# A change to a kernel

A Trainium2 kernel in raw Bass. Each change is traced through the code before it is run; then its result is given, and at the end why.

## The inputs

From the reference program:

~~~python
D_MODEL = 1024
BATCH = 1
SEQ = 256
DEPTH = 1
GRID_W = 64
CTX_LEN = 256
NORM_EPS = 1e-6
ROPE_BASE = 10000.0
MASK_VALUE = -1e30
DA_HEADS = 4
DA_HEAD_DIM = 64
Q_BLOCK = 128
WA_HEADS = 8
WA_KV_HEADS = 2
WA_GROUP = WA_HEADS // WA_KV_HEADS
WA_HEAD_DIM = 64
WINDOW = 128
BAND_BLOCK = WINDOW
QA_COLS = DA_HEADS * 2 * DA_HEAD_DIM
KA_COLS = DA_HEADS * 2 * DA_HEAD_DIM
VA_COLS = DA_HEADS * 2 * DA_HEAD_DIM
QB_COLS = WA_HEADS * WA_HEAD_DIM
KB_COLS = WA_KV_HEADS * WA_HEAD_DIM
VB_COLS = WA_KV_HEADS * WA_HEAD_DIM
IN_COLS = QA_COLS + KA_COLS + VA_COLS + QB_COLS + KB_COLS + VB_COLS
SPLIT_POINTS = [QA_COLS, QA_COLS + KA_COLS, QA_COLS + KA_COLS + VA_COLS,
                QA_COLS + KA_COLS + VA_COLS + QB_COLS,
                QA_COLS + KA_COLS + VA_COLS + QB_COLS + KB_COLS]
DA_OUT = DA_HEADS * 2 * DA_HEAD_DIM
WA_OUT = WA_HEADS * WA_HEAD_DIM
MIX_WIDTH = DA_OUT + WA_OUT
N_EXPERTS = 32
TOP_K = 4
D_EXPERT = 1024
SWIGLU_LIMIT = 7.0
MOBA_HEADS = 8
def setup_inputs(seed=0):
    out = dict(first_inputs(seed))
    for name, value in second_inputs(seed + 1).items():
        if name != "x":
            out[name + "_2"] = value
    return out
def setup_inputs(seed=0):
    import zlib
    import numpy as np
    out = dict(_drawn_inputs(seed))
    spreads = {}
    factors = {'norm1_g': 2.961,
     'lam_k1': 8.0,
     'lam_q2': 8.0,
     'sink': 64.0,
     'b_router': 3.815,
     'b_gate_up': 8.0,
     'b_down': 22.104,
     'norm_mem_2': 3.091,
     'ffn_conv_b_2': 3.446,
     'subln_g': 3.0,
     'swa_sinks_2': 4.478}
    for name, (base, spread) in spreads.items():
        noise = np.random.default_rng([zlib.crc32(name.encode()), seed]).standard_normal(out[name].shape)
        drawn = base * np.exp(spread * noise) if base else spread * noise
        out[name] = __import__('jax').numpy.asarray(drawn.astype(out[name].dtype))
    for name, factor in factors.items():
        out[name] = (out[name] * factor).astype(out[name].dtype)
    return out
~~~

## The kernel

This version passes the check below. Parts that the changes do not touch are left out, as marked.

~~~python
from contextlib import ExitStack
import numpy as np
# ... lines 3 to 8 stand in the diff
ACT = mybir.ActivationFunctionType
AX = mybir.AxisListType
P = 128
D = 1024
KC = D // P
T = 256
TT = T // P
GRID_W = 64
EPS = 1e-6
HD = 64
# ... lines 19 to 22 left out
N_EXPERTS = 32
# ... lines 24 to 27 left out
FFN = 2816
FC = FFN // P
SWIGLU_LIMIT = 7.0
SWIGLU_ALPHA = 1.702
# ... lines 32 to 37 stand in the diff
         ("mix_pre", 8), ("mix_post", 8), ("ffn_pre", 8), ("ffn_post", 8), ("mem_g", 8), ("subln", 1),
         ("conv_w", 132), ("conv_b", 44), ("cvec", 16), ("w_router", 256), ("lam", 256), ("sink", 8),
# ... lines 40 to 45 left out
AT_X = 0
# ... lines 47 to 56 left out
AT_G, AT_LIN, AT_SIGM, AT_U, AT_A, AT_AT, AT_Y = 16384, 16896, 17408, 17920, 18432, 18944, 19456
AT_PICK, AT_GT, AT_LAM = 19968, 20224, 23040
# ... lines 59 to 69 stand in the diff
    with ctx:
        def sb(name, shape, dt=F32):
# ... lines 72 to 80 stand in the diff
        scale2 = sb("scale2", [P, KC])
        csig = sb("csig", [P, 16])
        lamv = sb("lamv", [P, 4])
# ... lines 84 to 89 left out
        rsum = sb("rsum", [P, 2, 2])
# ... lines 91 to 105 left out
        most_i = sb("most_i", [P, 1], I32)
        ps = ctx.enter_context(nc.psum_tensor("ps", [P, 8, 512], F32))
        bias_rows = nc.dram_tensor("bias_rows", [16, 512], F32)
# ... lines 109 to 119 stand in the diff
                return v.rearrange("p (a b c) -> p a b c", a=shape[0], b=shape[1])
            return v
        def slot(u, a):
            return ring[:, u % RING, :].rearrange("p (a n) -> p a n", a=a)
        ident = col("ident")
        cos, sin = col("cos"), col("sin")
        xT = buf(AT_X, KC, T)
# ... lines 127 to 148 left out
        sq_m = buf(AT_PT + 1536, 2, T)
        sq2, sq3, sq4 = buf(AT_SQ2, 2, T), buf(AT_SQ3, 2, T), buf(AT_SQ4, 2, T)
        h, k_me, v_me = buf(AT_H, KC, T), buf(AT_KME, 4, T), buf(AT_VME, TT, 512)
# ... lines 152 to 163 stand in the diff
        small_in, x_in, ctx_in, bucket_in = sem("small_in"), sem("x_in"), sem("ctx_in"), sem("bucket_in")
        slot_full = [sem(f"slot_full{i}") for i in range(RING)]
        ada_mm, moe_units, more_units = sem("ada_mm"), sem("moe_units"), sem("more_units")
# ... lines 167 to 187 left out
        tm_mm, tm_set = sem("tm_mm"), sem("tm_set")
# ... lines 189 to 203 stand in the diff
                self.s_ready, self.sel_ready = sem(pre + "s_ready"), sem(pre + "sel_ready")
# ... lines 205 to 223 left out
        first = [blocks(w_mod, 512 * u, 512) for u in range(4)]
# ... lines 225 to 229 left out
        first += [blocks(w_mod, 512 * u, 512) for u in range(4, 12)]
        U_OUT = len(first)
        first += [blocks(w_out, 512 * u, 512) for u in range(2)]
# ... lines 233 to 257 stand in the diff
        COPIED = [i for i, (n, _) in enumerate(JOBS) if n[0] in "kv"]
# ... lines 259 to 274 left out
        def turn(kind, a, c=0):
# ... lines 276 to 279 left out
        KV_JOBS = (("k", 0, U_KV, 0), ("v", 0, U_KV + 1, 1), ("v", 1, U_KV + 1, 0), ("k", 1, U_KV2, 6))
        def kv_at(a):
# ... lines 282 to 293 stand in the diff
        NORM1, NORM_MEM, NORM2, NORM_FINAL, NORM_PRE, NORM_POST, NORM_FFN, NORM_LAST = range(8)
        def chain(engine, done):
            count = [0]
            def link(ins):
                count[0] += 1
                ins.then_inc(done, 1)
                engine.wait_ge(done, count[0])
            return link
        block = ctx.enter_context(nc.Block())
        freed = [(ada_mm, n + 1) for n in range(4)]
# ... lines 304 to 313 stand in the diff
                if u >= RING:
                    sp.wait_ge(*freed[u - RING])
                sp.dma_start(dst, src).then_inc(slot_full[u % RING], 16)
            gu_rows = w_gu.rearrange("e (k p) n -> e p k n", p=P)
            dn_rows = w_dn.rearrange("e (k p) n -> e p k n", p=P)
            def expert_unit(e, q):
                if q < 4:
                    return slot(U_MOE + q, 2), gu_rows[e, :, 2 * q:2 * q + 2, :]
                return slot(U_MOE + q, 4), dn_rows[e, :, 4 * (q - 4):4 * (q - 4) + 4, :]
            sp.dma_start(xT, io["xT"]).then_inc(x_in, 16)
# ... lines 324 to 330 stand in the diff
                for q in range(UNITS_EXPERT):
                    sp.wait_ge(moe_units, e * UNITS_EXPERT + (q + 1 - RING))
                    sp.dma_start(*expert_unit(e, q)).then_inc(slot_full[(U_MOE + q) % RING], 16)
            sp.wait_ge(most_set, 1)
            count = sp.value_load(most_i[0:1, 0:1], min_val=0, max_val=T)
            with sp.If(count > SLOTS):
                sp.wait_ge(moe_units, UNITS_EXPERT * N_EXPERTS)
                with sp.Fori(0, ROUNDS_MORE) as r:
                    with sp.Fori(0, N_EXPERTS) as e:
                        sp.wait_ge(more_units, r * (UNITS_EXPERT * N_EXPERTS) + e * UNITS_EXPERT + 1)
                        for q in range(UNITS_EXPERT):
# ... lines 342 to 348 stand in the diff
            sp.wait_ge(o_out, 16 * KC)
        def bias_loads(engine, group, landed):
            for qt in range(TT):
                keys, at = P * (qt + 1), P * qt
                for quad in range(4):
                    q_last = P * qt + 32 * quad + 31
                    src = bass.AP(bias_rows, 512 * 8 * group + T - 1 - q_last, [[1, 32], [512, 8], [1, keys]])
                    engine.dma_start(bias[32 * quad:32 * quad + 32, :, at:at + keys], src).then_inc(landed, 16)
# ... lines 357 to 366 left out
        def _(pe):
            def mm(out_, lhsT, rhs, start, stop, **kw):
                return nc.tensor.matmul(out_, lhsT, rhs, start=start, stop=stop, **kw)
# ... lines 370 to 373 left out
            def sum_squares(norm, src, bank, width, k0=0, k1=KC):
                for k in range(k0, k1):
                    pe.wait_ge(sq_set, KC * norm + k + 1)
                    mm(ps[:, bank, 0:width], ones[:], src[:, k % 2, :], k == 0, k == KC - 1).then_inc(sq_used, 1)
# ... lines 378 to 593 left out
            def round_pe(S, r, first):
# ... lines 595 to 614 left out
                with pe.Fori(0, N_EXPERTS // 2) as i:
                    for j in range(2):
# ... lines 617 to 621 left out
                        for n in range(2):
                            for half in range(2):
                                at = 1024 * half + 512 * n
                                mm(ps[SLOTS * half:SLOTS * half + SLOTS, n, :], esel, b_gu[:, at:at + 512], True, False)
                        for q in range(4):
# ... lines 627 to 629 left out
                            for kk in range(2):
                                k = 2 * q + kk
                                for n in range(2):
                                    for half in range(2):
                                        at = 1024 * half + 512 * n
# ... lines 635 to 676 left out
            with if_more(pe):
# ... lines 678 to 712 stand in the diff
            for n in range(C_EARLY):
                project_c(n)
            def scores_c(a):
# ... lines 716 to 722 stand in the diff
                for c in range(heads):
                    half = slice(HD * c, HD * c + HD)
# ... lines 725 to 732 left out
            def turn_c(a):
                kind, j, qt, keys, heads = step_c(a)
                if a >= 1:
                    pe.wait_ge(c_pts, a)
                pe.wait_ge(c_p, a + 1)
                nk = keys // P
# ... lines 739 to 745 stand in the diff
                nk = keys // P
# ... lines 747 to 769 left out
            pe.wait_ge(c_pvs, N_C)
# ... lines 771 to 779 stand in the diff
                    m = 2 * i + c
                    for k in range(4):
                        last = mm(ps[:, n % 2, T * c:T * c + T], w[:, k, P * m:P * m + P], oT[b][:, k, :],
# ... lines 783 to 845 stand in the diff
            A = nc.scalar.activation
            tables = [0]
            def load_table(func):
                at = tables[0]
# ... lines 850 to 896 left out
            def copy_job(n):
# ... lines 898 to 901 left out
                if name in ("ka", "kb"):
                    dst = ka if name == "ka" else kb
# ... lines 904 to 997 left out
            def round_act(S, r):
# ... lines 999 to 1006 left out
                with act.Fori(0, N_EXPERTS // 2) as i:
                    for j in range(2):
# ... lines 1009 to 1017 left out
                        A(aT_e, ps[:, 2, :].rearrange("p (a b) -> p a b", a=4), ACT.Copy).then_inc(S.at_ready, 1)
                        act.wait_ge(S.units, (r * N_EXPERTS + e) * UNITS_EXPERT + (UNITS_EXPERT + S.units0))
                        A(y_e, ps[:, 3, :], ACT.Copy).then_inc(S.y_ready, 1)
                act.wait_ge(S.round_done, r + 1)
            round_act(MAIN, 0)
            act.wait_ge(most_set, 1)
            with act.If(act.value_load(most_i[0:1, 0:1], min_val=0, max_val=T) > SLOTS):
# ... lines 1025 to 1044 stand in the diff
                act.wait_ge(x2_pre, k + 1)
                square(NORM_FINAL, k, sq2[:, k % 2], xT[:, k])
            root(NORM_FINAL)
# ... lines 1048 to 1057 stand in the diff
                    kind, j, qt, keys, heads = step_c(s)
                    nk = keys // P
                    act.wait_ge(c_pt, s + 1)
                    if s >= 2:
                        act.wait_ge(c_pv, s - 1)
                    A(pT_c[s % 2][:, 0:heads, 0:nk, :],
                      ps[:, 2, 0:P * heads * nk].rearrange("p (a b c) -> p a b c", a=heads, b=nk),
                      ACT.Copy).then_inc(c_pts, 1)
                if a < N_C:
                    kind, j, qt, keys, heads = step_c(a)
# ... lines 1068 to 1074 stand in the diff
                          scale=MEM_SCALE if kind == 2 else 1.0, accum_out=esum[:, b, c:c + 1]).then_inc(c_exp, 1)
                    if kind == 1:
                        for c in range(heads):
                            A(esink[:, b, c:c + 1], col("swa_sink")[:, 2 * j + c:2 * j + c + 1], ACT.Exp,
# ... lines 1079 to 1116 stand in the diff
                    act.wait_ge(y_mm, m // 2 + 1)
                square(NORM_LAST, m, sq4[:, m % 2], ps[:, 4 + m // 2, T * (m % 2):T * (m % 2) + T])
            root(NORM_LAST)
        @block.vector
        def _(dve):
# ... lines 1122 to 1138 left out
            V.tensor_scalar(shuf, ps[:, 7, :], 1.0 / D, EPS, ALU.mult, ALU.add).then_inc(ms_set, 1)
            dve.wait_ge(root_set, 1)
            link(V.reciprocal(r1, rope1))
            for k in range(KC):
                V.tensor_tensor(hx[:, k, 0:T], xT[:, k], r1[:, 0:T], ALU.mult)
# ... lines 1144 to 1152 stand in the diff
                return V.scalar_tensor_tensor(dst, src, g, rinv, ALU.mult, ALU.mult)
            def ada_columns(n, bank):
# ... lines 1155 to 1173 left out
            def rope(n):
# ... lines 1175 to 1178 left out
                if name in ("qa", "qb"):
                    w, dst = 2 * T, (qa if name == "qa" else qb)[:, 2 * i:2 * i + 2]
                else:
                    w, dst = T, (ka if name == "ka" else kb)[:, i:i + 1, 0:T]
# ... lines 1183 to 1350 left out
            for m in range(KC):
                V.scalar_tensor_tensor(xT[:, m], ps[:, 4 + m // 2, T * (m % 2):T * (m % 2) + T], modcol[:, 40 + m, 0:1],
                                       xT[:, m], ALU.mult, ALU.add).then_inc(x2_pre, 1)
# ... lines 1354 to 1362 stand in the diff
                banks = ps[:, 4 + 2 * b:4 + 2 * b + heads, 0:keys]
# ... lines 1364 to 1376 left out
                V.tensor_scalar(negm[:, b, 0:heads], mx[:, b, 0:heads], -MEM_SCALE if kind == 2 else -1.0, None,
                                ALU.mult).then_inc(c_max, 1)
            def normalise_c(s):
                kind, j, qt, keys, heads = step_c(s)
# ... lines 1381 to 1383 left out
                if kind == 1:
                    dve.wait_ge(c_sink, 2 * (s - 7))
# ... lines 1386 to 1401 stand in the diff
                chunks = slice(2 * i, 2 * i + 2)
                dve.wait_ge(br_mm, n + 1)
                src = ps[:, n % 2, :].rearrange("p (a b) -> p a b", a=2)
                if b == 0:
                    V.scalar_tensor_tensor(merged[:, chunks], gate[b][:, chunks], 1.0, src, ALU.add,
                                           ALU.mult).then_inc(br_used, 1)
                else:
                    V.scalar_tensor_tensor(part[n % 2], gate[b][:, chunks], 1.0, src, ALU.add,
                                           ALU.mult).then_inc(br_used, 1)
                    dve.wait_ge(br_used, n + 1)
# ... lines 1412 to 1430 stand in the diff
                    for tap, late in ((1, 1), (0, 2)):
                        for c in range(2):
                            ch = FC * two + 2 * n + c
                            src = ps[:, 2 * (n % 2) + two, T * c:T * c + T]
                            if tap:
                                dve.wait_ge(tap2_set, 4 * n + 2 * two + 2)
                            last = V.scalar_tensor_tensor(u[:, c, late:T], src[:, 0:T - late],
                                                          col("conv_w")[:, 44 * tap + ch:44 * tap + ch + 1], u[:, c, late:T],
                                                          ALU.mult, ALU.add)
                        if tap:
# ... lines 1441 to 1449 stand in the diff
                if k < KC:
                    times(y[:, k], ps[:, 4 + k // 2, T * (k % 2):T * (k % 2) + T],
                          col("ffn_post")[:, k:k + 1]).then_inc(y_set, 1)
                if k >= 1:
                    dve.wait_ge(y_set, k)
                    V.tensor_tensor(xT[:, k - 1], xT[:, k - 1], y[:, k - 1], ALU.add).then_inc(o_set, 1)
# ... lines 1456 to 1461 left out
def shape_constants():
    f = np.float32
    p = np.arange(P)
    tok = np.arange(T)
# ... lines 1466 to 1479 left out
    half = NUM_BUCKETS // 2
# ... lines 1481 to 1494 left out
    for name, src in (("b_mod", "b_mod"), ("norm1_g", "norm1_g"), ("norm2_g", "norm2_g"), ("final_g", "final_g"),
                      ("mix_pre", "norm_mix_pre_2"), ("mix_post", "norm_mix_post_2"), ("ffn_pre", "norm_ffn_pre_2"),
                      ("ffn_post", "norm_ffn_post_2"), ("mem_g", "norm_mem_2"), ("subln", "subln_g"),
                      ("conv_w", "ffn_conv_w_2"), ("conv_b", "ffn_conv_b_2")):
# ... lines 1499 to 1502 left out
    for name, src in (("sink", "sink"), ("swa_sink", "swa_sinks_2"), ("b_router", "b_router")):
# ... lines 1504 to 1524 left out
~~~

## The check

Each version is built for the chip and then run in the instruction-level simulator with its race detector on. The run must end, and the outputs must be finite and agree with the reference within bounds. A version can fail by a data race, a semaphore race, a deadlock, NaN or inf, wrong values, a read of memory that it has not written, or a refusal by the build. The simulator fills memory that was never written with NaN and refuses most reads of bytes that still belong to an earlier tile. The race detector takes semaphore waits and drains, with what follows from them, as order. Queue order serves between TensorE's matmuls and transposes, except in the row-tile case below; on another engine it does not order a compute instruction's write after an earlier compute instruction's read, whatever the distance. It also counts as data races, when nothing orders them, two engines on one PSUM bank and 32-partition quadrant, reads included; two matmuls from different row tiles of one tiling mode into one bank and quadrant; and two Pool instructions in which different Q7 cores both read or both write the same 16 partitions, the cores being counted from each operand's start partition. A wait on an engine's compute instruction covers its earlier compute instructions. Most reads of SBUF or PSUM bytes last written under another tensor's name are refused, padding included.

## Change 1, to the kernel above

~~~diff
--- before.py
+++ after.py
@@ -3,6 +3,7 @@
 import concourse.bass as bass
 from concourse import mybir
 F32 = mybir.dt.float32
+F32R = mybir.dt.float32r
 I32 = mybir.dt.int32
 U32 = mybir.dt.uint32
 ALU = mybir.AluOpType
@@ -32,6 +33,9 @@
 NUM_BUCKETS = 32
 RING = 6
 SLOT = 4096
+RING2 = RING - 1
+PART = 1024
+HI_PARTS = SLOT // PART
 UNITS_EXPERT = 6
 SMALL = [("ident", 128), ("tri", 128), ("cos", T), ("sin", T), ("wmask", 2 * P), ("iota_slot", 128),
          ("iota_expert", 32), ("b_mod", 48), ("norm1_g", 8), ("norm2_g", 8), ("final_g", 8),
@@ -59,11 +63,10 @@
 AT_SQ2 = 24320
 AT_H, AT_QMB, AT_KMB = 2048, 6144, 7168
 AT_VMB, AT_VSW, AT_KSW, AT_QSW, AT_QME = 13312, 14336, 14592, 15104, 16128
-AT_S2, AT_E2, AT_P2, AT_PT2, AT_OMB = 17152, 18176, 19200, 20224, 21248
-AT_OSW, AT_OME = 6144, 7168
+AT_S2, AT_E2, AT_PT2, AT_HI = 17152, 18176, 19200, 20224
 AT_GMB, AT_GSW, AT_GME = 8192, 22272, 10240
-AT_MERGED, AT_MIX, AT_SQ3 = 13312, 15360, 17408
-AT_FT, AT_UB, AT_GELU, AT_SQ4 = 4096, 9728, 11776, 12288
+AT_MERGED, AT_MIX, AT_SQ3 = 4096, 15360, 17408
+AT_FT, AT_UB, AT_GELU, AT_SQ4, AT_FHI = 4096, 9728, 11776, 12288, 13312
 ARENA = 25088
 def build(nc, io, out):
     ctx = ExitStack()
@@ -72,9 +75,13 @@
             return ctx.enter_context(nc.sbuf_tensor(name, shape, dt))
         def sem(name):
             return ctx.enter_context(nc.semaphore(name))
-        ring = sb("ring", [P, RING, SLOT])
+        with nc.sbuf_tensor("ring", [P, RING, SLOT], F32) as ring:
+            pass
+        ring_r = sb("ring_r", [P, RING, SLOT], F32R)
+        with nc.sbuf_tensor("arena", [P, ARENA], F32) as arena:
+            pass
+        arena_r = sb("arena_r", [P, ARENA], F32R)
         small = sb("small", [P, SMALL_N])
-        arena = sb("arena", [P, ARENA])
         ones = sb("ones", [P, P])
         modcol = sb("modcol", [P, 48, 2])
         scale1 = sb("scale1", [P, KC, 2])
@@ -109,11 +116,11 @@
         def col(name):
             at, width = SMALL_AT[name]
             return small[:, at:at + width]
-        def buf(at, *shape):
+        def buf(at, *shape, of=arena):
             n = 1
             for s in shape:
                 n *= s
-            v = arena[:, at:at + n]
+            v = of[:, at:at + n]
             if len(shape) == 2:
                 return v.rearrange("p (a b) -> p a b", a=shape[0])
             if len(shape) == 3:
@@ -152,12 +159,15 @@
         q_mb, k_mb, v_mb = buf(AT_QMB, 4, T), buf(AT_KMB, 4, T), buf(AT_VMB, TT, 512)
         q_sw, k_sw, v_sw = buf(AT_QSW, 4, T), buf(AT_KSW, 2, T), buf(AT_VSW, TT, P)
         q_me = buf(AT_QME, 4, T)
-        s_c, e_c, p_c = buf(AT_S2, 2, 2, T), buf(AT_E2, 2, 2, T), buf(AT_P2, 2, 2, T)
+        s_c, e_c = buf(AT_S2, 2, 2, T), buf(AT_E2, 2, 2, T)
         pT_c = [buf(AT_PT2 + 512 * b, 2, 2, P) for b in range(2)]
-        oT = [buf(AT_OMB, 4, T), buf(AT_OSW, 4, T), buf(AT_OME, 4, T)]
+        oT = [q_mb, q_sw, q_me]
         gate = [buf(AT_GMB, KC, T), buf(AT_GSW, KC, T), buf(AT_GME, KC, T)]
         merged, mix = buf(AT_MERGED, KC, T), buf(AT_MIX, KC, T)
         fT = buf(AT_FT, FC, T)
+        x_hi, h_lo = buf(AT_HI, KC, T, of=arena_r), buf(AT_H, KC, T, of=arena_r)
+        merged_lo = buf(AT_MERGED, KC, T, of=arena_r)
+        f_hi, f_lo = buf(AT_FHI, FC, T, of=arena_r), buf(AT_FT, FC, T, of=arena_r)
         u_gate = [buf(AT_UB + 1024 * b, 2, T) for b in range(2)]
         u_val = [buf(AT_UB + 1024 * b + 512, 2, T) for b in range(2)]
         gelu = buf(AT_GELU, 2, T)
@@ -189,15 +199,18 @@
         rank_mm, rank_set, most_set = sem("rank_mm"), sem("rank_set"), sem("most_set")
         gt_mm, gt_set, mem_set = sem("gt_mm"), sem("gt_set"), sem("mem_set")
         x2_pre, x2_set, h_set = sem("x2_pre"), sem("x2_set"), sem("h_set")
-        c_mm, c_act = sem("c_mm"), sem("c_act")
+        w_hi_set, w_lo_set, part_mm, c_act = sem("w_hi_set"), sem("w_lo_set"), sem("part_mm"), sem("c_act")
+        h_hi_set, h_lo_set = sem("h_hi_set"), sem("h_lo_set")
+        mg_hi_set, mg_lo_set, f_hi_set, f_lo_set = (sem("mg_hi_set"), sem("mg_lo_set"), sem("f_hi_set"),
+                                                    sem("f_lo_set"))
         kv_mm, kv_act = sem("kv_mm"), sem("kv_act")
         c_sc, c_max, c_exp, c_sink, c_p = sem("c_sc"), sem("c_max"), sem("c_exp"), sem("c_sink"), sem("c_p")
         c_pt, c_pts, c_pv, c_pvs = sem("c_pt"), sem("c_pts"), sem("c_pv"), sem("c_pvs")
         br_mm, br_used, mg_set = sem("br_mm"), sem("br_used"), sem("mg_set")
-        mix_mm, mix_set, x3_set, h2_set = sem("mix_mm"), sem("mix_set"), sem("x3_set"), sem("h2_set")
-        up_mm, tap2_set, conv_set, gelu_set, f_set = (sem("up_mm"), sem("tap2_set"), sem("conv_set"),
+        mix_set, x3_set = sem("mix_set"), sem("x3_set")
+        tap2_set, conv_set, gelu_set, f_set = (sem("tap2_set"), sem("conv_set"),
                                                       sem("gelu_set"), sem("f_set"))
-        dn_mm, y_mm, y_set, o_set, o_out = sem("dn_mm"), sem("y_mm"), sem("y_set"), sem("o_set"), sem("o_out")
+        y_mm, y_set, o_set, o_out = sem("y_mm"), sem("y_set"), sem("o_set"), sem("o_out")
         class MoeSems:
             def __init__(self, pre):
                 self.gather_mm, self.x_ready = sem(pre + "gather_mm"), sem(pre + "x_ready")
@@ -233,25 +246,27 @@
         U_KV2 = len(first)
         first += [blocks(w_kv, 256, 256)]
         U_MOE = len(first)
-        U_C = U_MOE + UNITS_EXPERT * N_EXPERTS
-        V_IN = U_C
+        V_IN = 0
         second = [blocks(w_in2, 512 * u, 512) for u in range(4)] + [blocks(w_in2, 2048, 256)]
         second += [blocks(w_in2, 2304 + 512 * u, 512) for u in range(7)]
-        V_BR = U_C + len(second)
+        V_BR = len(second)
         second += [rows(io[n][0], 0, 4) for n in ("w_branch_moba_2", "w_branch_swa_2", "w_branch_mem_2")]
-        V_OUT = U_C + len(second)
+        V_OUT = len(second)
         second += [blocks(w_out2, 512 * u, 512) for u in range(2)]
-        V_UP = U_C + len(second)
+        V_UP = len(second)
         second += [blocks(w_up, 512 * u, 512) for u in range(FC // 2)]
-        V_DN = U_C + len(second)
+        V_DN = len(second)
         second += [rows(w_down2, 4 * u, min(4, FC - 4 * u)) for u in range((FC + 3) // 4)]
-        def unit_dst(u, src):
+        def unit_dst(index, src):
             n = 1
             for s in src.shape[1:]:
                 n *= s
-            return ring[:, u % RING, 0:n].rearrange("p (k n) -> p k n", k=src.shape[1])
+            return ring[:, index, 0:n].rearrange("p (k n) -> p k n", k=src.shape[1])
         def filled(u):
             return 16 * (u // RING + 1)
+        def filled_c(c):
+            before = len(range(c % RING2, U_MOE + UNITS_EXPERT * N_EXPERTS, RING))
+            return 16 * (before + c // RING2 + 1)
         JOBS = ([("qa", 0), ("qa", 1)] + [("ka", i) for i in range(4)] + [("va", i) for i in range(4)]
                 + [("qb", 0), ("qb", 1), ("kb", 0), ("kb", 1), ("vb", 0)])
         ROPED = [i for i, (n, _) in enumerate(JOBS) if n[0] in "qk"]
@@ -282,12 +297,34 @@
             return a - KV_STEP if KV_STEP <= a < ADA_STEP else None
         def ada_at(a):
             return 4 + a - ADA_STEP if ADA_STEP <= a < ADA_STEP + 8 else None
-        C_JOBS = ([("qmb", 0), ("qmb", 1), ("kmb", 0), ("kmb", 1),
-                   ("vmb", 0), ("vmb", 1), ("qsw", 0), ("qsw", 1), ("ksw", 0), ("vsw", 0), ("qme", 0), ("qme", 1)]
-                  + [("gate", i) for i in range(12)])
+        C_JOBS = ([("qmb", 0), ("qmb", 1), ("kmb", 0), ("kmb", 1), ("vmb", 0), ("vmb", 1), ("qsw", 0), ("qsw", 1),
+                   ("kvsw", 0), ("qme", 0), ("qme", 1)] + [("gate", i) for i in range(12)])
         C_EARLY, N_C = 6, 24
         def c_filler(a):
-            return C_EARLY + a if a < 14 else (C_EARLY + a - 2 if 16 <= a < 20 else None)
+            return C_EARLY + a if a < 13 else (C_EARLY + a - 3 if 16 <= a < 20 else None)
+        C_UNIT = {"qmb": 0, "kmb": 1, "vmb": 2, "qsw": 3, "kvsw": 4, "qme": 5}
+        PARTS = []
+        for name, i in C_JOBS:
+            u = V_IN + (C_UNIT[name] if name != "gate" else 6 + i // 2)
+            PARTS += [(u, 2 * P if name == "kvsw" else 512, 2 * (i % 2) + c) for c in range(2)]
+        J_OUT = len(PARTS) // 2
+        PARTS += [(V_OUT + m // 4, 512, m % 4) for m in range(KC)]
+        J_UP = len(PARTS) // 2
+        PARTS += [(V_UP + n, 512, m) for n in range(FC // 2) for m in range(4)]
+        J_DN = len(PARTS) // 2
+        PARTS += [(V_DN + f // 4, None, f % 4) for f in range(FC)]
+        N_JOBS = len(PARTS) // 2
+        def part_of(n, of):
+            c, width, i = PARTS[n]
+            v = of[:, c % RING2, :]
+            if width is None:
+                return v[:, PART * i:PART * i + PART].rearrange("p (k n) -> p k n", k=KC)
+            return v[:, 0:KC * width].rearrange("p (k n) -> p k n", k=KC)[:, :, P * i:P * i + P]
+        def part_hi(n):
+            at = PART * (n % HI_PARTS)
+            return ring_r[:, RING2, at:at + PART].rearrange("p (k n) -> p k n", k=KC)
+        def done(j):
+            return 2 * j + 2
         def step_c(a):
             kind, j, qt = a // 8, a % 8 // 2, a % 2
             return kind, j, qt, (T if kind == 2 else P * (qt + 1)), (1 if kind == 2 else 2)
@@ -304,10 +341,9 @@
         freed += [(proj_mm, 2), (proj_mm, 6), (proj_mm, 10), (proj_mm, 12), (proj_mm, 15)]
         freed += [(kv_mm, 1), (kv_mm, 3)]
         freed += [(ada_mm, n + 1) for n in range(4, 12)] + [(out_mm, 2), (out_mm, 4), (kv_mm, 4)]
-        freed += [(moe_units, n + 1) for n in range(UNITS_EXPERT * N_EXPERTS)]
-        freed += [(c_mm, 2 * n + 2) for n in range(12)]
-        freed += [(br_mm, 4 * n + 4) for n in range(3)] + [(mix_mm, 2), (mix_mm, 4)]
-        freed += [(up_mm, 2 * n + 2) for n in range(FC // 2)] + [(dn_mm, n + 1) for n in range((FC + 3) // 4)]
+        freed_c = [(br_mm, 4 * (c - V_BR) + 4) if V_BR <= c < V_OUT
+                   else (part_mm, 1 + max(n for n, part in enumerate(PARTS) if part[0] == c))
+                   for c in range(len(second))]
         @block.sync
         def _(sp):
             def load(u, dst, src):
@@ -324,7 +360,7 @@
             sp.dma_start(hx[:, :, T:2 * T], io["ctxT"]).then_inc(ctx_in, 16)
             sp.dma_start(memT, io["memT"]).then_inc(mem_in, 16)
             for u, src in enumerate(first):
-                load(u, unit_dst(u, src), src)
+                load(u, unit_dst(u % RING, src), src)
             for q in range(UNITS_EXPERT):
                 load(U_MOE + q, *expert_unit(0, q))
             with sp.Fori(1, N_EXPERTS) as e:
@@ -342,7 +378,12 @@
                             sp.dma_start(*expert_unit(e, q)).then_inc(more_full[(U_MOE + q) % RING], 16)
                 sp.wait_ge(more_units, ROUNDS_MORE * UNITS_EXPERT * N_EXPERTS + 1)
             for c, src in enumerate(second):
-                load(U_C + c, unit_dst(U_C + c, src), src)
+                at = c % RING2
+                if c < RING2:
+                    sp.wait_ge(moe_units, UNITS_EXPERT * (N_EXPERTS - 1) + (at - U_MOE) % RING + 1)
+                else:
+                    sp.wait_ge(*freed_c[c - RING2])
+                sp.dma_start(unit_dst(at, src), src).then_inc(slot_full[at], 16)
             for k in range(KC):
                 sp.wait_ge(o_set, k + 1)
                 sp.dma_start(out[:, k, :], xT[:, k, :]).then_inc(o_out, 16)
@@ -678,35 +719,41 @@
                 pe.sem_inc(more_units, 1)
                 with pe.Fori(0, ROUNDS_MORE) as r:
                     round_pe(MORE, r, None)
-            C_UNIT = {"qmb": (V_IN, 0), "kmb": (V_IN + 1, 0), "vmb": (V_IN + 2, 0),
-                      "qsw": (V_IN + 3, 0), "ksw": (V_IN + 4, 0), "vsw": (V_IN + 4, P), "qme": (V_IN + 5, 0)}
-            def project_c(n):
-                name, i = C_JOBS[n]
-                u, c0 = C_UNIT[name] if name != "gate" else (V_IN + 6 + i // 2, 0)
-                m0 = 2 * (i % 2)
-                w = ring[:, u % RING, 0:2048].rearrange("p (k n) -> p k n", k=KC) if u == V_IN + 4 else slot(u, KC)
-                pe.wait_ge(slot_full[u % RING], filled(u))
-                if n >= 2:
-                    pe.wait_ge(c_act, n - 1)
-                src = h
+            def split_product(o, hi, lo, x_hi_, x_lo_, first, last):
+                mm(o, hi, x_hi_, first, False, skip_group_check=True)
+                mm(o, hi, x_lo_, False, False, skip_group_check=True)
+                return mm(o, lo, x_hi_, False, last, skip_group_check=True)
+            def columns(n, o, hi, lo):
+                w_hi, w_lo = part_hi(n), part_of(n, ring_r)
+                pe.wait_ge(w_lo_set, n + 1)
+                for k in range(KC):
+                    if n == 0:
+                        pe.wait_ge(h_lo_set, k + 1)
+                    if n == 2 * J_UP:
+                        pe.wait_ge(h_lo_set, KC + k + 1)
+                    last = split_product(o, w_hi[:, k, :], w_lo[:, k, :], hi[:, k, :], lo[:, k, :], k == 0, k == KC - 1)
+                last.then_inc(part_mm, 1)
+            def rows_of(n, o, hi, lo):
+                w_hi, w_lo = part_hi(n), part_of(n, ring_r)
+                pe.wait_ge(w_lo_set, n + 1)
+                for t in range(TT):
+                    tok = slice(P * t, P * t + P)
+                    for k in range(KC):
+                        last = split_product(o[:, t], hi[:, k, tok], lo[:, k, tok], w_hi[:, k, :], w_lo[:, k, :], k == 0,
+                                             k == KC - 1)
+                last.then_inc(part_mm, 1)
+            def project_c(j):
+                name, i = C_JOBS[j]
+                if j >= 2:
+                    pe.wait_ge(c_act, j - 1)
                 for c in range(2):
-                    o = ps[:, n % 2, T * c:T * c + T]
-                    for k in range(KC):
-                        if n == 0 and c == 0:
-                            pe.wait_ge(h_set, k + 1)
-                        if name == "ksw":
-                            for half in range(2):
-                                last = mm(ps[HD * half:HD * half + HD, n % 2, T * c:T * c + T],
-                                          w[:, k, HD * c:HD * c + HD], src[:, k, :], k == 0, k == KC - 1)
-                        elif name == "vsw":
-                            last = mm(ps[:, n % 2, P * c:P * c + P], src[:, k, P * c:P * c + P], w[:, k, P:2 * P],
-                                      k == 0, k == KC - 1)
-                        elif name == "vmb":
-                            if c == 0:
-                                last = mm(ps[:, n % 2, :], src[:, k, P * i:P * i + P], w[:, k, :], k == 0, k == KC - 1)
-                        else:
-                            last = mm(o, w[:, k, P * (m0 + c):P * (m0 + c) + P], src[:, k, :], k == 0, k == KC - 1)
-                last.then_inc(c_mm, 1)
+                    n = 2 * j + c
+                    if name == "vmb":
+                        rows_of(n, ps[:, j % 2, :].rearrange("p (c t n) -> p c t n", c=2, t=TT)[:, c], x_hi, h_lo)
+                    elif name == "kvsw" and c:
+                        rows_of(n, ps[:, j % 2, T:2 * T].rearrange("p (t n) -> p t n", t=TT), x_hi, h_lo)
+                    else:
+                        columns(n, ps[:, j % 2, T * c:T * c + T], x_hi, h_lo)
             sum_squares(NORM_FINAL, sq2, 2, T)
             pe.wait_ge(ms_set, NORM_FINAL + 1)
             sum_squares(NORM_PRE, sq2, 2, T)
@@ -716,7 +763,7 @@
                 kind, j, qt, keys, heads = step_c(a)
                 b = a % 2
                 if a % 8 == 0:
-                    pe.wait_ge(c_act, (C_EARLY, C_EARLY + 4, C_EARLY + 6)[kind])
+                    pe.wait_ge(c_act, (C_EARLY, C_EARLY + 3, C_EARLY + 5)[kind])
                 if a >= 2:
                     pe.wait_ge(c_exp, sum(step_c(s)[4] for s in range(a - 1)))
                 queries = slice(P * qt, P * qt + P)
@@ -739,7 +786,7 @@
                 for c in range(heads):
                     for kt in range(nk):
                         at = P * (nk * c + kt)
-                        last = nc.tensor.transpose(ps[:, 2, at:at + P], p_c[:, a % 2, c, P * kt:P * kt + P], ident)
+                        last = nc.tensor.transpose(ps[:, 2, at:at + P], e_c[:, a % 2, c, P * kt:P * kt + P], ident)
                 last.then_inc(c_pt, 1)
             def values_c(a):
                 kind, j, qt, keys, heads = step_c(a)
@@ -771,9 +818,8 @@
             pe.wait_ge(c_act, len(C_JOBS))
             for n in range(12):
                 b, i = n // 4, n % 4
-                u = V_BR + b
-                w = slot(u, 4)
-                pe.wait_ge(slot_full[u % RING], filled(u))
+                w = ring[:, (V_BR + b) % RING2, :].rearrange("p (k n) -> p k n", k=4)
+                pe.wait_ge(slot_full[(V_BR + b) % RING2], filled_c(V_BR + b))
                 if n >= 2:
                     pe.wait_ge(br_used, n - 1)
                 for c in range(2):
@@ -783,63 +829,44 @@
                                   k == 0, k == 3)
                 last.then_inc(br_mm, 1)
             for n in range(4):
-                u = V_OUT + n // 2
-                w = slot(u, KC)
-                pe.wait_ge(slot_full[u % RING], filled(u))
                 if n == 0:
                     pe.wait_ge(br_used, 12)
-                    pe.wait_ge(mg_set, 8)
+                    pe.wait_ge(mg_lo_set, 4)
                 if n >= 2:
                     pe.wait_ge(mix_set, n - 1)
                 for c in range(2):
-                    m = 2 * (n % 2) + c
-                    for k in range(KC):
-                        last = mm(ps[:, n % 2, T * c:T * c + T], w[:, k, P * m:P * m + P], merged[:, k, :],
-                                  k == 0, k == KC - 1)
-                last.then_inc(mix_mm, 1)
+                    columns(2 * (J_OUT + n) + c, ps[:, n % 2, T * c:T * c + T], x_hi, merged_lo)
             sum_squares(NORM_POST, sq3, 2, T)
             pe.wait_ge(ms_set, NORM_POST + 1)
             sum_squares(NORM_FFN, sq3, 2, T)
             pe.wait_ge(ms_set, NORM_FFN + 1)
             for n in range(FC // 2):
-                u = V_UP + n
-                w = ring[:, u % RING, :].rearrange("p (k two n) -> p k two n", k=KC, two=2)
-                pe.wait_ge(slot_full[u % RING], filled(u))
                 if n >= 2:
                     pe.wait_ge(conv_set, 2 * (n - 1))
                 for two in range(2):
                     for c in range(2):
-                        for k in range(KC):
-                            if n == 0 and two == 0 and c == 0:
-                                pe.wait_ge(h2_set, k + 1)
-                            last = mm(ps[:, 2 * (n % 2) + two, T * c:T * c + T], w[:, k, two, P * c:P * c + P],
-                                      h[:, k, :], k == 0, k == KC - 1)
-                    last.then_inc(up_mm, 1)
-            for n in range((FC + 3) // 4):
-                u = V_DN + n
-                nk = min(4, FC - 4 * n)
-                w = ring[:, u % RING, 0:nk * D].rearrange("p (k n) -> p k n", k=nk)
-                pe.wait_ge(slot_full[u % RING], filled(u))
-                pe.wait_ge(f_set, min(2 * n + 2, FC // 2))
-                def down(m, kk):
-                    f = 4 * n + kk
-                    return mm(ps[:, 4 + m // 2, T * (m % 2):T * (m % 2) + T], w[:, kk, P * m:P * m + P], fT[:, f, :],
-                              f == 0 and m % 2 == 0, f == FC - 1, skip_group_check=True)
-                if n < FC // 4:
-                    for kk in range(nk):
-                        for m in range(KC):
-                            last = down(m, kk)
-                    last.then_inc(dn_mm, 1)
-                else:
-                    for m in range(KC):
-                        for kk in range(nk):
-                            last = down(m, kk)
-                        if m % 2:
-                            last.then_inc(y_mm, 1)
-                        if m == 1:
-                            pe.wait_ge(conv_set, FC)
-                        if m > 1 and m % 2:
-                            sum_squares(NORM_LAST, sq4, 0, T, m - 3, m - 1)
+                        columns(2 * (J_UP + 2 * n + two) + c, ps[:, 2 * (n % 2) + two, T * c:T * c + T], x_hi, h_lo)
+            def down(f, m):
+                n = 2 * J_DN + f
+                return split_product(ps[:, 4 + m // 2, T * (m % 2):T * (m % 2) + T], part_hi(n)[:, m, :],
+                                     part_of(n, ring_r)[:, m, :], f_hi[:, f, :], f_lo[:, f, :], f == 0 and m % 2 == 0,
+                                     f == FC - 1)
+            for f in range(FC - 2):
+                pe.wait_ge(w_lo_set, 2 * J_DN + f + 1)
+                pe.wait_ge(f_lo_set, f // 2 + 1)
+                for m in range(KC):
+                    last = down(f, m)
+                last.then_inc(part_mm, 1)
+            pe.wait_ge(w_lo_set, 2 * N_JOBS)
+            pe.wait_ge(f_lo_set, FC // 2)
+            pe.wait_ge(conv_set, FC)
+            for m in range(KC):
+                for f in (FC - 2, FC - 1):
+                    last = down(f, m)
+                if m % 2:
+                    last.then_inc(y_mm, 1)
+                if m > 1 and m % 2:
+                    sum_squares(NORM_LAST, sq4, 0, T, m - 3, m - 1)
             sum_squares(NORM_LAST, sq4, 0, T, KC - 2, KC)
         @block.scalar
         def _(act):
@@ -1025,20 +1052,30 @@
                 with act.Fori(0, ROUNDS_MORE) as r:
                     round_act(MORE, r)
             load_table(ACT.Sqrt)
+            def split_hi(j):
+                for n in (2 * j, 2 * j + 1):
+                    act.wait_ge(slot_full[PARTS[n][0] % RING2], filled_c(PARTS[n][0]))
+                    if n >= HI_PARTS:
+                        act.wait_ge(part_mm, n - HI_PARTS + 1)
+                    A(part_hi(n), part_of(n, ring), ACT.Copy).then_inc(w_hi_set, 1)
             def copy_c(n):
                 name, i = C_JOBS[n]
-                act.wait_ge(c_mm, n + 1)
+                act.wait_ge(part_mm, done(n))
                 src = ps[:, n % 2, :]
                 pair = src.rearrange("p (a b) -> p a b", a=2)
                 if name == "gate":
                     A(gate[i // 4][:, 2 * (i % 4):2 * (i % 4) + 2], pair, ACT.Tanh, scale=0.5).then_inc(c_act, 1)
                     return
-                if name == "vsw":
-                    dst, src = v_sw, ps[:, n % 2, 0:2 * P].rearrange("p (a b) -> p a b", a=2)
-                elif name[0] == "v":
-                    dst = v_mb[:, i]
+                if name == "kvsw":
+                    for kv in range(2):
+                        for half in range(2):
+                            A(k_sw[HD * half:HD * half + HD, kv], ps[HD * kv:HD * kv + HD, n % 2, 0:T], ACT.Copy)
+                    dst, src = v_sw, ps[:, n % 2, T:2 * T].rearrange("p (a b) -> p a b", a=2)
+                elif name == "vmb":
+                    dst = v_mb[:, :, 2 * P * i:2 * P * i + 2 * P].rearrange("p t (c n) -> p c t n", c=2)
+                    src = src.rearrange("p (c t n) -> p c t n", c=2, t=TT)
                 else:
-                    to = {"qmb": q_mb, "kmb": k_mb, "qsw": q_sw, "ksw": k_sw, "qme": q_me}[name]
+                    to = {"qmb": q_mb, "kmb": k_mb, "qsw": q_sw, "qme": q_me}[name]
                     dst, src = to[:, 2 * i:2 * i + 2], pair
                 A(dst, src, ACT.Copy).then_inc(c_act, 1)
             for k in range(KC):
@@ -1048,10 +1085,16 @@
             for k in range(KC):
                 act.wait_ge(x2_set, k + 1)
                 square(NORM_PRE, k, sq2[:, k % 2], xT[:, k])
+            split_hi(0)
             root(NORM_PRE)
             load_table(ACT.Exp)
+            for k in range(KC):
+                act.wait_ge(h_set, k + 1)
+                A(x_hi[:, k], h[:, k], ACT.Copy).then_inc(h_hi_set, 1)
+            split_hi(1)
             for n in range(C_EARLY):
                 copy_c(n)
+                split_hi(n + 2)
             for a in range(N_C + 2):
                 if 1 <= a <= N_C:
                     s = a - 1
@@ -1068,7 +1111,7 @@
                     b = a % 2
                     act.wait_ge(c_max, a + 1)
                     if a >= 2:
-                        act.wait_ge(c_p, a - 1)
+                        act.wait_ge(c_pt, a - 1)
                     for c in range(heads):
                         src = s_c[:, b, c, 0:keys] if kind < 2 else ps[:, 4 + 2 * b, 0:keys]
                         A(e_c[:, b, c, 0:keys], src, ACT.Exp, bias=negm[:, b, c:c + 1],
@@ -1079,38 +1122,57 @@
                               bias=negm[:, b, c:c + 1]).then_inc(c_sink, 1)
                 if c_filler(a) is not None:
                     copy_c(c_filler(a))
+                    split_hi(c_filler(a) + 2)
                 if a >= 2:
                     kind, j, qt, keys, heads = step_c(a - 2)
                     act.wait_ge(c_pv, a - 1)
                     A(oT[kind][:, j, P * qt:P * qt + P], ps[:, 3, 0:P], ACT.Copy).then_inc(c_pvs, 1)
             load_table(ACT.Sqrt)
+            for i in range(4):
+                act.wait_ge(mg_set, 4 + i + 1)
+                A(x_hi[:, 2 * i:2 * i + 2], merged[:, 2 * i:2 * i + 2], ACT.Copy).then_inc(mg_hi_set, 1)
             for n in range(4):
-                act.wait_ge(mix_mm, n + 1)
+                act.wait_ge(part_mm, done(J_OUT + n))
                 A(mix[:, 2 * n:2 * n + 2], ps[:, n % 2, :].rearrange("p (a b) -> p a b", a=2),
                   ACT.Copy, scale=0.5).then_inc(mix_set, 1)
+                if n < 3:
+                    split_hi(J_OUT + n + 2)
             for k in range(KC):
                 act.wait_ge(mix_set, k // 2 + 1)
                 square(NORM_POST, k, sq3[:, k % 2], mix[:, k])
             root(NORM_POST)
+            split_hi(J_UP + 1)
             for k in range(KC):
                 act.wait_ge(x3_set, k + 1)
                 square(NORM_FFN, k, sq3[:, k % 2], xT[:, k])
             root(NORM_FFN)
             load_table(ACT.Gelu_apprx_tanh)
+            for k in range(KC):
+                act.wait_ge(h_set, KC + k + 1)
+                A(x_hi[:, k], h[:, k], ACT.Copy).then_inc(h_hi_set, 1)
+            def hidden_hi(n):
+                act.wait_ge(f_set, n + 1)
+                A(f_hi[:, 2 * n:2 * n + 2], fT[:, 2 * n:2 * n + 2], ACT.Copy).then_inc(f_hi_set, 1)
             for n in range(FC // 2):
                 if n >= 2:
                     act.wait_ge(f_set, n - 1)
                 for two in range(2):
-                    act.wait_ge(up_mm, 2 * n + two + 1)
+                    act.wait_ge(part_mm, done(J_UP + 2 * n + two))
                     for c in range(2):
                         ch = FC * two + 2 * n + c
                         A((u_gate, u_val)[two][n % 2][:, c], ps[:, 2 * (n % 2) + two, T * c:T * c + T], ACT.Identity,
                           bias=col("conv_b")[:, ch:ch + 1],
                           scale=col("conv_w")[:, 88 + ch:89 + ch]).then_inc(tap2_set, 1)
+                    split_hi(J_UP + 2 * n + two + 2)
                 act.wait_ge(conv_set, 2 * n + 1)
                 if n >= 1:
                     act.wait_ge(f_set, n)
                 A(gelu, u_gate[n % 2], ACT.Gelu_apprx_tanh).then_inc(gelu_set, 1)
+                if n >= 1:
+                    hidden_hi(n - 1)
+            hidden_hi(FC // 2 - 1)
+            for j in range(J_DN + 2, N_JOBS):
+                split_hi(j)
             load_table(ACT.Sqrt)
             for m in range(KC):
                 if m % 2 == 0:
@@ -1144,9 +1206,11 @@
                 last = V.tensor_tensor(hx[:, k, T:2 * T], hx[:, k, T:2 * T], r1[:, T:2 * T], ALU.mult)
             link(last)
             rinv = nrm[:, 0]
-            def inverse_rms(norm, bank):
+            def inverse_rms(norm, bank, meanwhile=None):
                 dve.wait_ge(sq_used, KC * (norm + 1))
                 V.tensor_scalar(nrm[:, 0], ps[:, bank, 0:T], 1.0 / D, EPS, ALU.mult, ALU.add).then_inc(ms_set, 1)
+                if meanwhile is not None:
+                    meanwhile()
                 dve.wait_ge(root_set, norm + 1)
                 link(V.reciprocal(rinv, nrm[:, 1]))
             def times(dst, src, g):
@@ -1354,9 +1418,24 @@
             inverse_rms(NORM_FINAL, 2)
             for k in range(KC):
                 times(xT[:, k], xT[:, k], col("final_g")[:, k:k + 1]).then_inc(x2_set, 1)
-            inverse_rms(NORM_PRE, 2)
-            for k in range(KC):
-                times(h[:, k], xT[:, k], col("mix_pre")[:, k:k + 1]).then_inc(h_set, 1)
+            def split_lo(j):
+                for n in (2 * j, 2 * j + 1):
+                    dve.wait_ge(w_hi_set, n + 1)
+                    V.tensor_tensor(part_of(n, ring_r), part_of(n, ring), part_hi(n).bitcast(F32),
+                                    ALU.subtract).then_inc(w_lo_set, 1)
+            def normed_parts(g, before):
+                for k in range(KC + 2):
+                    if k < KC:
+                        times(h[:, k], xT[:, k], col(g)[:, k:k + 1]).then_inc(h_set, 1)
+                    if k >= 2:
+                        dve.wait_ge(h_hi_set, before + k - 1)
+                        V.tensor_tensor(h_lo[:, k - 2], h[:, k - 2], x_hi[:, k - 2].bitcast(F32),
+                                        ALU.subtract).then_inc(h_lo_set, 1)
+            inverse_rms(NORM_PRE, 2, lambda: split_lo(0))
+            normed_parts("mix_pre", 0)
+            split_lo(1)
+            for n in range(C_EARLY):
+                split_lo(n + 2)
             def maxima_c(a):
                 kind, j, qt, keys, heads = step_c(a)
                 b = a % 2
@@ -1386,16 +1465,16 @@
                     link(V.tensor_tensor(tot[:], esum[:, b], esink[:, b], ALU.add))
                     total = tot[:]
                 link(V.reciprocal(rsum[:, b, 0:heads], total))
-                if s >= 2:
-                    dve.wait_ge(c_pt, s - 1)
                 for c in range(heads):
-                    last = V.tensor_scalar(p_c[:, b, c, 0:keys], e_c[:, b, c, 0:keys], rsum[:, b, c:c + 1], None, ALU.mult)
+                    last = V.tensor_scalar(e_c[:, b, c, 0:keys], e_c[:, b, c, 0:keys], rsum[:, b, c:c + 1], None, ALU.mult)
                 last.then_inc(c_p, 1)
             for a in range(N_C + 1):
                 if a >= 1:
                     normalise_c(a - 1)
                 if a < N_C:
                     maxima_c(a)
+                if c_filler(a) is not None:
+                    split_lo(c_filler(a) + 2)
             part = [buf(AT_E2 + 512 * b, 2, T) for b in range(2)]
             for n in range(12):
                 b, i = n // 4, n % 4
@@ -1412,19 +1491,28 @@
                     if b == 2:
                         dve.wait_ge(mg_set, n - 7)
                     V.tensor_tensor(merged[:, chunks], merged[:, chunks], part[n % 2], ALU.add).then_inc(mg_set, 1)
-            inverse_rms(NORM_POST, 2)
+            for i in range(4):
+                dve.wait_ge(mg_hi_set, i + 1)
+                V.tensor_tensor(merged_lo[:, 2 * i:2 * i + 2], merged[:, 2 * i:2 * i + 2],
+                                x_hi[:, 2 * i:2 * i + 2].bitcast(F32), ALU.subtract).then_inc(mg_lo_set, 1)
+            for n in range(3):
+                split_lo(J_OUT + n + 2)
+            inverse_rms(NORM_POST, 2, None)
             for k in range(KC):
                 last = times(mix[:, k], mix[:, k], col("mix_post")[:, k:k + 1])
             link(last)
             for k in range(KC):
                 V.tensor_tensor(xT[:, k], xT[:, k], mix[:, k], ALU.add).then_inc(x3_set, 1)
-            inverse_rms(NORM_FFN, 2)
-            for k in range(KC):
-                times(h[:, k], xT[:, k], col("ffn_pre")[:, k:k + 1]).then_inc(h2_set, 1)
+            inverse_rms(NORM_FFN, 2, lambda: split_lo(J_UP + 1))
+            normed_parts("ffn_pre", KC)
             def product(n):
                 dve.wait_ge(gelu_set, n + 1)
                 dve.wait_ge(conv_set, 2 * n + 2)
                 V.tensor_tensor(fT[:, 2 * n:2 * n + 2], gelu, u_val[n % 2], ALU.mult).then_inc(f_set, 1)
+            def hidden_lo(n):
+                dve.wait_ge(f_hi_set, n + 1)
+                V.tensor_tensor(f_lo[:, 2 * n:2 * n + 2], fT[:, 2 * n:2 * n + 2],
+                                f_hi[:, 2 * n:2 * n + 2].bitcast(F32), ALU.subtract).then_inc(f_lo_set, 1)
             for n in range(FC // 2):
                 for two in range(2):
                     u = (u_gate, u_val)[two][n % 2]
@@ -1441,9 +1529,16 @@
                             link(last)
                         else:
                             last.then_inc(conv_set, 1)
+                    split_lo(J_UP + 2 * n + two + 2)
                 if n >= 1:
                     product(n - 1)
+                if n >= 2:
+                    hidden_lo(n - 2)
             product(FC // 2 - 1)
+            hidden_lo(FC // 2 - 2)
+            hidden_lo(FC // 2 - 1)
+            for j in range(J_DN + 2, N_JOBS):
+                split_lo(j)
             inverse_rms(NORM_LAST, 0)
             y = buf(AT_UB, KC, T)
             for k in range(KC + 1):
~~~

### Trace

1. Hunks in order.
- F32R is added, with RING2=5, PART=1024, HI_PARTS=4.
- The arena map drops P2, OMB, OSW and OME, adds AT_HI=20224 and AT_FHI=13312, and moves merged to 4096.
- `ring`/`ring_r` and `arena`/`arena_r` are two names each for the same bytes.
- `oT` becomes `[q_mb, q_sw, q_me]`, and p_c becomes e_c in place.
- Five semaphores go (c_mm, mix_mm, h2_set, up_mm, dn_mm); nine arrive (w_hi_set, w_lo_set, part_mm, h_hi_set, h_lo_set, mg_hi_set, mg_lo_set, f_hi_set, f_lo_set).
- Second-phase units use five slots through `filled_c` and `freed_c`; ring slot 5 holds four hi parts.
- ksw and vsw merge into kvsw, so the fillers and c_act waits shift.
- PE uses `split_product`, ACT `split_hi`, DVE `split_lo`, `normed_parts` and `hidden_lo`.

2. Counts. C_JOBS is 11+12=23, so PARTS has 46 entries and J_OUT=23. Eight more give J_UP=27, 44 more give J_DN=49, and 22 more give 120 and N_JOBS=60. `second` is 12+3+2+11+6=34 units. For the up units, index 2*(27+2n+two)+c has m=2*two+c, column 128m = 256*two+128c, which is the old `(k two n)` layout. A down part is one row block of 1024, viewed as eight 128-column pieces.

3. `freed` loses its expert entries. The printed entries are 4+5+2+8+3=22. The last `load` is U_MOE+5 and reads freed[U_MOE-1]. The printed pieces of `first` give 4+5+2+8+2+1=22, so index 21 exists.

4. First loads of the second phase. With U_MOE=22, slot 0 waits for moe_units ≥ 186+2+1, the last expert unit in slot 0; slot 4 waits for 187. `filled_c` counts first-phase fills of the slot with period RING, then adds c//5+1. Since 192 is a multiple of 6, the loop's slots match that count. Later fills: c=5 waits part_mm 4 (parts 0..3 of unit 0), c=17 waits br_mm 4, c=33 waits for f=3. Can an increment race with a wait on slot_full? Each refill after a split unit follows the last part's matmuls, which follow DVE, which follows ACT's wait; a refill after a branch unit follows PE's own wait through `br_mm`. None can.

5. Slot 5 as hi store: is an expert's data still read there? ACT's `split_hi(0)` follows the x2_set waits; those follow DVE's wait on sq_used, from PE matmuls after both expert rounds. That is ordered. Reuse: part n waits part_mm ≥ n-3, so part n-4 is consumed. PE consumed it after w_lo_set, so DVE's read is over too.

6. Names. DMA writes `ring`, ACT and DVE read `ring`, DVE rewrites the part as `ring_r`, and PE reads `ring_r`. Branch units are written and read as `ring`. h, merged and fT are read as `arena` before being overwritten as `arena_r`, and h is written anew as `arena` before its second reading. x_hi and f_hi are always `arena_r`, bitcast included. Is any lo read while still under the fp32 name? `w_lo_set`, `h_lo_set`, `mg_lo_set` and `f_lo_set` each precede the matmul.

7. In-place subtraction. `normed_parts`: DVE writes h[k], ACT waits h_set k+1 and writes x_hi[k], and DVE waits h_hi_set before reading both. That covers DVE's own read after write. For the second pass the counts are KC+k+1 on h_set and 8+k-1 on h_hi_set; PE waits 8+k+1 on h_lo_set at n=54. merged: ACT waits mg_set 5+i, the b=2 sum of chunk i. x_hi's PE readers in job 22 finish before br_mm, and the J_OUT jobs before part_mm 54, so both overwrites are ordered.

8. Arena overlaps. x_hi 20224..22272 lies between pT_c (19200..20224) and gate_sw (22272). f_hi 13312..18944 covers mix, sq3 and most of e_c; mix is last read before x3_set, and sq3 before NORM_FFN's ms_set. merged 4096..6144: AT_KME and AT_VME are left out and might lie there, but DVE writes merged only after br_mm 1, behind all value products on PE. fT overwrites merged_lo after DVE has waited on NORM_POST's sq_used.

9. oT over q. Output of step s goes to `oT[kind][:, j, P*qt:...]`, the block of q that step s alone scored, after c_pv s+1. No later step reads it. e_c: exp of step a waits c_pt a-1, the transposes of step a-2. DVE scales in place before c_p. `part` reuses e_c after br_mm, also ordered.

10. kvsw: columns 0..127 of the 256-wide unit are K and 128..255 V. K lands with head 0 on partitions 0..63 and head 1 on 64..127; four ACT copies duplicate each onto both halves, and the following V copy's c_act covers them. Every float32r output spans 128 partitions, so no column tile is asked for. The shift of 64 partitions starts at 0 or 64 on both sides; the Trainium skill states no rule against it. vmb: PSUM order (c t n) against v_mb viewed as c t n, which agree. Attention waits: kind 1 needs jobs through 8, count 9=6+3; kind 2 through 10, count 11=6+5.

11. Fillers: a=0..12 gives jobs 6..18, a=16..19 gives 19..22, and splits run to 24. Then 25..27, 28, the up loop to 50, and the last loop 51..59: no gap on either engine. Is there a cycle? Project f needs the split made after copy f-2, so PE is two jobs ahead. PE's attention loop order is left out; with the turn of the previous step before project, as ACT's order suggests, nothing closes. Split 24 needs unit 15, which needs part_mm 42, job 20: already run.

12. Up loop. ACT at (n, two) writes tap 2 with the bias, then runs split_hi; DVE adds the other two taps, then split_lo. gelu n waits f_set n, from product(n-1), which follows split_lo of two=1, already fed. hidden_lo(n-2) waits hidden_hi(n-2), done in ACT's iteration n-1. No cycle. Last: n=10 splits job 50.

13. PSUM. In each bank the second half's start clears bits only after the first half's group has ended, and data stay. Down: m even starts at f=0 and clears the bank; m odd's first product finds clear bits and overwrites, the next two add. The last two f rows increment no part_mm; the highest wait is 116 (n=119), reached at f=17. Bank 0 is used for NORM_LAST after conv_set 22.

14. Values: hi·hi+hi·lo+lo·hi leaves only lo·lo and rounding, which is small. The Trainium skill gives no float32r width, but storing hi as float32r and subtracting it makes lo hold the remainder.

15. Space: two pairs share bytes, so growth is nil. Semaphores grow by four; the full total cannot be formed.

16. Weighing: no printed line leaves a hazard. The riskiest new access is the rewriting of hi parts in slot 5, closed by `act.wait_ge(part_mm, n - HI_PARTS + 1)`. Remaining doubt lies in the hidden PE loop order and the aliasing allocation. The forecast is a pass.

Verdict before the run: it passes the check (chance of passing: 84 in 100).

### Result

The version passed the check.

## Why change 1 passed

A near version failed with a data race:

~~~text
RaceCondition: Single-core race (core 0)
WRITE(arena) without proper synchronization with prior op READ(arena) which is PE instruction #4842, but this WRITE is only synchronized with PE instructions through #4837.
Prior Instruction I-3800 :  PE Matmult out=[dt.float32@ps_set+256:[[4096, 128], [1, 256]]] in=[dt.float32@arena_set+15104:[[25088, 128], [1, 256]], dt.float32@ring_set+12416:[[24576, 128], [1, 128]]] start_tensor_calc=True stop_tensor_calc=False tile_size=(128, 128) tile_position=(0, 0) 
[cut]
~~~

From that version to this one:

~~~diff
--- before.py
+++ after.py
@@ -66,5 +66,5 @@
 AT_S2, AT_E2, AT_PT2, AT_HI = 17152, 18176, 19200, 20224
 AT_GMB, AT_GSW, AT_GME = 8192, 22272, 10240
-AT_MERGED, AT_MIX, AT_SQ3 = 13312, 15360, 17408
+AT_MERGED, AT_MIX, AT_SQ3 = 4096, 15360, 17408
 AT_FT, AT_UB, AT_GELU, AT_SQ4, AT_FHI = 4096, 9728, 11776, 12288, 13312
 ARENA = 25088
~~~

The place most easily broken is the arena reuse. The change sets `oT = [q_mb, q_sw, q_me]`, so the attention outputs stay in the q buffers until the branch products read them. `merged` must therefore miss all three, or each of its writes there must wait for the last branch product that reads those bytes.

With `AT_MERGED` at 4096 it spans 4096 to 6144 and ends where `q_mb` begins. In the near version it spanned 13312 to 15360, over the first 256 columns of `q_sw` at 15104.

The message fits exactly. `arena_set+15104` is `oT[1][:, 0, :]`. `ring_set+12416` is 3\*4096+128, slot 3, the slot of unit `V_BR + 1` = 13, at m=1. So the read is branch job n=4, c=1, k=0. Each job has eight matmuls. #4837 ends job 3, and #4842 is the fifth of job 4.

The write is therefore likely DVE's n=3 `merged[:, chunks]`, columns 14848 to 15360. It waits only `dve.wait_ge(br_mm, n + 1)`, that is 4, while PE enters job 4 after `br_used` 3.

The deciding rule comes from code and message: a write by one engine needs a wait covering every earlier read of its bytes by another engine. At 4096 `merged` shares no bytes with `oT`, so its writes need no wait for those reads. `AT_KME` and `AT_VME` are not printed, but every value product precedes the first branch product on PE.

On a chip. No chip run of this version is shown, and a pass in the simulator leaves that open.

The trace in hindsight. The forecast was right. Steps 8 and 9 carry it: step 8 places `merged` at 4096..6144 behind `br_mm` 1, and step 9 shows that outputs written into q are not scored again. Neither sets `merged` against `q_sw` or follows `oT` into the branch products, the spot where the near version failed; step 16 ranked slot 5 as riskiest instead. One statement in step 3 is false: it calls all the pieces of `first` printed, while lines 225 to 229 are left out, so its 5+2 is not read from there; the 22 printed entries of `freed` are counted rightly. Steps 8 and 11 left `AT_KME`, `AT_VME` and the PE loop order open; the run settles these doubts for the simulator only, as it does the aliased allocation.

To carry over. When a change makes a result stay in a buffer that used to die earlier, list every buffer laid over its full column range, and check that each write there waits for the result's last reader.
